# A change to a kernel

A Trainium2 kernel in raw Bass. Each change is traced through the code before it is run; then its result is given, and at the end why.

## The inputs

From the reference program:

~~~python
D_MODEL = 1024
BATCH = 1
SEQ = 512
DEPTH = 1
CHUNK = 64
EPS = 1e-6
FFN_DIM = 2816
GLA_HEADS = 4
GLA_DK = D_MODEL // 2
GLA_DV = D_MODEL
GLA_HK = GLA_DK // GLA_HEADS
GLA_HV = GLA_DV // GLA_HEADS
GLA_GK_RANK = 16
GLA_GATE_NORM = 16.0
SSM_D_INNER = 2 * D_MODEL
SSM_HEADDIM = 64
SSM_HEADS = SSM_D_INNER // SSM_HEADDIM
SSM_GROUPS = 8
SSM_HPG = SSM_HEADS // SSM_GROUPS
SSM_DSTATE = 128
SSM_CONV = 4
SSM_CONV_DIM = SSM_D_INNER + 2 * SSM_GROUPS * SSM_DSTATE
ATT_HEADS = 16
ATT_HD = D_MODEL // ATT_HEADS
ATT_W = ATT_HEADS * ATT_HD
ATT_LEFT_CHUNKS = 8
ATT_MAX_REL = 256
N_BRANCH = 3
IN_SIZES = (GLA_DK, GLA_DK, GLA_DV, GLA_DV, GLA_GK_RANK, SSM_D_INNER, SSM_CONV_DIM, SSM_HEADS, ATT_W, ATT_W, ATT_W, N_BRANCH * D_MODEL)
N_IN = sum(IN_SIZES)
kernel_name = 'hybrid_gla_ssd_chunkattn_macaron'
F32 = jnp.float32
~~~

The reference program's inputs, by name, type and shape:

~~~text
x: float32 [1, 512, 1024]
ffn1_norm: float32 [1, 1024]
ffn1_w_gate: float32 [1, 1024, 2816]
ffn1_w_up: float32 [1, 1024, 2816]
ffn1_w_down: float32 [1, 2816, 1024]
mix_norm: float32 [1, 1024]
w_in: float32 [1, 1024, 15408]
gla_w_gk: float32 [1, 16, 512]
gla_b_gk: float32 [1, 512]
gla_norm: float32 [1, 256]
ssm_conv_w: float32 [1, 4, 4096]
ssm_conv_b: float32 [1, 4096]
ssm_dt_bias: float32 [1, 32]
ssm_A_log: float32 [1, 32]
ssm_D: float32 [1, 32]
ssm_norm: float32 [1, 2048]
attn_rel_bias: float32 [1, 513, 16]
gate_bias: float32 [1, 3072]
w_branch_gla: float32 [1, 1024, 1024]
w_branch_ssm: float32 [1, 2048, 1024]
w_branch_attn: float32 [1, 1024, 1024]
w_out: float32 [1, 1024, 1024]
ffn2_norm: float32 [1, 1024]
ffn2_w_gate: float32 [1, 1024, 2816]
ffn2_w_up: float32 [1, 1024, 2816]
ffn2_w_down: float32 [1, 2816, 1024]
final_norm: float32 [1024]
~~~

## The kernel

This version passes the check below. Parts that the changes do not touch are left out, as marked.

~~~python
from contextlib import ExitStack
import numpy as np
import concourse.bass as bass
from concourse import mybir
F32 = mybir.dt.float32
F32R = mybir.dt.float32r
ALU = mybir.AluOpType
ACT = mybir.ActivationFunctionType
P = 128
T = 512
D = 1024
KT = D // P
# ... lines 13 to 20 left out
HS = NG * HPG
# ... lines 22 to 27 left out
SLAB = 1024
RING = 3
# ... lines 30 to 42 left out
N_SLABS = N_DOWN2 + 3 * KT
DOWN_K = ((0, 8), (8, 15), (15, 22))
W_SSM = 1
W_MERGE1 = W_SSM + 6 * NG
# ... lines 47 to 53 stand in the diff
C_DTB = C_ALOG + HS
NCST = C_DTB + HS
class At:
    def __init__(self, k, i=0, per=0):
        self.k, self.i, self.per = k, i, per
    def __add__(self, d):
        return At(self.k + d, self.i, self.per)
    @property
    def value(self):
        return self.k + self.per * self.i if self.per else self.k
    @property
    def slot(self):
        return self.k % RING
    @property
    def turn(self):
        return self.k // RING + ((self.per // RING) * self.i if self.per else 0)
    @property
    def free(self):
        return self.turn + 1
    @property
    def read(self):
        return self.turn + 2
ROUND = {
# ... lines 77 to 82 left out
    "vector": {
        "conv_const": 1, "group_const": 1, "group_norm": 1, "seg_ready": 1, "xdt_ready": 1, "xte_ready": 1, "cb_masked": 1,
        "m_ready": 1, "conv_done": 4, "ssm_chain": 13, "ssm_y": 4, "ssm_scaled": 2, "ssm_lo": 2,
# ... lines 86 to 98 left out
def after(name, r, j=0):
    return PER[name] * (r + 1) + j + 1
def last(name, r):
    return PER[name] * (r + 1) + PER[name] if not isinstance(r, int) or r >= 0 else PER[name]
def build(nc, a, out):
    ctx = ExitStack()
    with ctx:
# ... lines 106 to 109 left out
        UH = sb("UH", [P, KT, T], F32R, r)
        UL = sb("UL", [P, KT, T], F32R, r)
# ... lines 112 to 117 left out
        RAW = sb("RAW", [P, RING, SLAB])
# ... lines 119 to 133 left out
        WH, WL = (WH01, WH2), (WL01, WL2)
        cst = sb("cst", [P, NCST])
        ident = sb("ident", [P, P])
        ones = sb("ones", [P, P])
        upto_t = sb("upto_t", [P, P])
# ... lines 139 to 146 left out
        SC = sb("SC", [P, 32, HS])
# ... lines 148 to 175 left out
        XT = sb("XT", [P, 2, T], F32, w)
        BT = sb("BT", [P, T], F32, w)
        CT = sb("CT", [P, T], F32, w)
# ... lines 179 to 193 left out
        cum_turned = sb("cum_turned", [P, P], F32, prep)
# ... lines 195 to 248 left out
        I01 = ctx.enter_context(nc.psum_tensor("I01", [P, 2 * T], F32))
        I2 = ctx.enter_context(nc.psum_tensor("I2", [P, T], F32))
        I34 = ctx.enter_context(nc.psum_tensor("I34", [P, 2 * T], F32))
        kept_rows = nc.dram_tensor("kept_rows", (2, TT * HS, CH), F32, kind="Internal").ap()
        sems = {}
        def sem(name):
            sems[name] = ctx.enter_context(nc.semaphore(name))
            return sems[name]
        slab_landed = [sem(f"slab_landed{s}") for s in range(RING)]
        split_hi, split_lo, slab_done = sem("split_hi"), sem("split_lo"), sem("slab_done")
        g_free = [sem(f"g_free{s}") for s in range(3)]
        gate_scaled, gate_ready, gate_rms, hid_ready, hh_ready, hl_ready = (
            sem("gate_scaled"), sem("gate_ready"), sem("gate_rms"), sem("hid_ready"), sem("hh_ready"), sem("hl_ready"))
        h_updated, squared, acc_updated = sem("h_updated"), sem("squared"), sem("acc_updated")
        acc_clear = sem("acc_clear")
        norm_sums, norm_var, norm_rstd, norm_bc = (
            sem("norm_sums"), sem("norm_var"), sem("norm_rstd"), sem("norm_bc"))
        ut_ready, uh_ready, ul_ready = sem("ut_ready"), sem("uh_ready"), sem("ul_ready")
# ... lines 267 to 272 stand in the diff
        m_sum, m_final, mh_ready, ml_ready = sem("m_sum"), sem("m_final"), sem("mh_ready"), sem("ml_ready")
        out_ready, stored, last_done = sem("out_ready"), sem("stored"), sem("last_done")
        dt_act, dt_dve, dt_pe = sem("dt_act"), sem("dt_dve"), sem("dt_pe")
        rows_turned, rows_copied, rows_kept, rows_landed, decay_bounded = (
            sem("rows_turned"), sem("rows_copied"), sem("rows_kept"), sem("rows_landed"), sem("decay_bounded"))
        gk_act, gk_dve, gk_pe, gk_pool = sem("gk_act"), sem("gk_dve"), sem("gk_pe"), sem("gk_pool")
        bias_landed = [sem(f"bias_landed{s}") for s in range(2)]
        bias_masked = sem("bias_masked")
        taps = sem("taps")
        for group in ROUND.values():
            for name in group:
                sem(name)
# ... lines 285 to 292 left out
        def slab(W, n):
            o = SLAB * (n.slot % 2) + (TM_LATER if token_major(n) else 0)
            return W[n.slot // 2][:, o:o + SLAB]
        def update(c):
            bank, k = c % 2, c // 2 % 2
            return (I01, I34)[c // 4][:, bank * T + k * 256:bank * T + (k + 1) * 256]
# ... lines 299 to 305 left out
        def head_psum(e, col, width):
            if col < 2 * T:
                return (I01, I34)[e][:, col:col + width]
            return I2[:, 256 * e + col - 2 * T:256 * e + col - 2 * T + width]
        block = ctx.enter_context(nc.Block())
        @block.sync
        def _(sp):
            slabs = a["slabs"]
            def load(n):
                sp.dma_start(RAW[:, n.slot:n.slot + 1, :],
# ... lines 316 to 322 stand in the diff
            sp.wait_ge(x_landed[KT - 1], 16)
            load(At(2))
            sp.dma_start(cst[:, C_CONV:], a["cst"][:, C_CONV:]).then_inc(cst_rest, 16)
            sp.wait_ge(consts, N_CONSTS)
            for k in range(3):
                sp.dma_start(wgk_raw[32 * k:32 * k + 16, :], a["wgk"]).then_inc(wgk_landed, 16)
            with sp.Fori(1, N_SLABS // RING) as i:
                for j in range(RING):
                    n = At(j, i, RING)
                    sp.wait_ge(split_lo, n.value - (RING - 1))
                    load(n)
            for n in range(N_SLABS // RING * RING, N_SLABS):
                sp.wait_ge(split_lo, n - (RING - 1))
                load(At(n))
            for m in range(0, KT, 2):
                sp.wait_ge(out_ready, m + 2)
                sp.dma_start(out[:, m:m + 2, HALVES[0]], h[:, m:m + 2, HALVES[0]]).then_inc(stored, 16)
        @block.gpsimd
        def _(pool):
# ... lines 342 to 352 left out
            link(nc.gpsimd.memset(ident[:], 0.0))
            link(nc.gpsimd.affine_select(out=ident[:], in_=ident[:], compare_op=ALU.not_equal, fill=1.0, base=0,
                                         pattern=[[-1, P]], channel_multiplier=1))
            link(nc.gpsimd.affine_select(out=upto_t[:], in_=ones[:], compare_op=ALU.is_gt, fill=0.0, base=0,
                                         pattern=[[-1, P]], channel_multiplier=1))
            link(nc.gpsimd.memset(upto_t[CH:P, 0:CH], 0.0))
            link(nc.gpsimd.tensor_copy(after_r[:], upto_t[:]))
            link(nc.gpsimd.affine_select(out=upto_t[:], in_=ones[:], compare_op=ALU.is_ge, fill=0.0, base=0,
                                         pattern=[[1, P]], channel_multiplier=-1))
            link(nc.gpsimd.memset(upto_t[0:CH, CH:P], 0.0))
            link(nc.gpsimd.tensor_copy(causal[0:CH, :], upto_t[0:CH, 0:CH]))
            link(nc.gpsimd.tensor_copy(causal[CH:P, :], upto_t[CH:P, CH:P]))
# ... lines 365 to 394 left out
            nc.gpsimd.tensor_tensor(WGK[32:64, :], wgk_raw[32:64, :], WGK[32:64, :].bitcast(F32),
                                    ALU.subtract).then_inc(wgk_split, 1)
# ... lines 397 to 418 left out
        def _(pe):
            mm = nc.tensor.matmul
            pe.wait_ge(consts, 1)
            for _ in range(WARM):
                mm(I2[:, 0:P], ones[:], ones[:], start=True, stop=True)
            for name, k in ROUND["tensor"].items():
                pe.sem_inc(sems[name], k)
            def need_slab(n):
                pe.wait_ge(split_lo, n.value + 1)
            def blocks(dst, n, k0, k1, RH, RL, begin, end):
                ins = None
                for which, (W, R) in enumerate(((WH, RH), (WH, RL), (WL, RH))):
                    for k in range(k0, k1):
                        ins = mm(dst, slab(W, n)[:, (k - k0) * P:(k - k0 + 1) * P], R[:, k, :],
                                      start=begin and which == 0 and k == k0,
                                      stop=end and which == 2 and k == k1 - 1)
                return ins
            def fm(dst, n, RH, RL):
                need_slab(n)
# ... lines 438 to 443 stand in the diff
                which, k0 = piece // 2, piece % 2 * 4
                W, R = ((WH, RH), (WH, RL), (WL, RH))[which]
                for k in range(k0, k0 + 4):
                    ins = mm(dst, slab(W, n)[:, k * P:(k + 1) * P], R[:, k, :], start=piece == 0 and k == 0,
                             stop=piece == 5 and k == KT - 1)
                if piece == 5:
                    ins.then_inc(slab_done, 1)
            def fm_fresh(dst, n, stage, source=(UH, UL, uh_ready, ul_ready), before=None):
                RH, RL, hi_ready, lo_ready = source
                need_slab(n)
                for k in range(KT):
# ... lines 455 to 457 left out
                    mm(dst, slab(WH, n)[:, k * P:(k + 1) * P], RH[:, k, :], start=k == 0, stop=False)
                    mm(dst, slab(WL, n)[:, k * P:(k + 1) * P], RH[:, k, :], start=False, stop=False)
                    pe.wait_ge(lo_ready, 8 * stage + k + 1)
# ... lines 461 to 479 stand in the diff
                ins.then_inc(slab_done, 1)
# ... lines 481 to 491 stand in the diff
                if j == TT - 1 and which == 2:
                    ins.then_inc(slab_done, 2)
            def bank_free(wn):
                pe.wait_ge(g_free[wn.slot], wn.free)
            def bank_read(wn):
                pe.wait_ge(g_free[wn.slot], wn.read)
            def norm_total(k):
                pe.wait_ge(acc_updated, RES0 + 8 * k + 8)
                for j in range(TT):
                    ins = mm(I2[:, j:j + 1], acc[:, j * P:(j + 1) * P], ones[:, 0:1], start=True, stop=True)
                ins.then_inc(norm_sums, 1)
            def last_sums():
                pe.wait_ge(squared, 8 * 3 + KT + 1)
                for j in (0, 1):
                    ins = mm(G[:, 0, j:j + 1], sq[:, 1, 256 + j * P:256 + (j + 1) * P], ones[:, 0:1], start=False,
                             stop=True, skip_group_check=True)
                ins.then_inc(norm_sums, 1)
            def first_sums():
                pe.wait_ge(acc_updated, RES0 + 8 * 3 + KT)
                for j in (0, 1):
                    ins = mm(I2[:, j:j + 1], acc[:, j * P:(j + 1) * P], ones[:, 0:1], start=True, stop=True)
                ins.then_inc(norm_sums, 1)
                for j in (0, 1):
                    mm(G[:, 0, j:j + 1], acc[:, 256 + j * P:256 + (j + 1) * P], ones[:, 0:1], start=j == 0, stop=False,
                       skip_group_check=True)
            def keep_warm(count):
                for _ in range(count):
                    mm(I01[:, 0:P], ones[:], ones[:], start=True, stop=True)
            def spread_half(half_no):
                pe.wait_ge(norm_rstd, 4 + half_no)
                bank = (I34[:, T:2 * T], I01[:, 0:T])[half_no]
                for j in (0, 1):
                    ins = mm(bank[:, j * P:(j + 1) * P], rstd4[:, 2 * half_no + j:2 * half_no + j + 1].to_broadcast([P, P]),
                             ident[:], start=True, stop=True)
                ins.then_inc(norm_bc, 1)
            def last_half(half_no, steps):
                n0 = N_DOWN2 + 3 * (KT - 1)
                dst = (I01[:, T:T + 256], I34[:, 0:256])[half_no]
                for c, which in steps:
                    n, (k0, k1) = At(n0 + c), DOWN_K[c]
                    need_slab(n)
                    W, R = ((WH, HH), (WH, HL), (WL, HH))[which]
# ... lines 534 to 543 left out
            def ffn(f):
# ... lines 545 to 557 left out
                if f == 0:
# ... lines 559 to 567 left out
                    fm(I34[:, T:], n + 5, UH, UL)
# ... lines 569 to 572 left out
                else:
                    for piece in range(6):
                        fm_piece(G[:, (n + 1).slot, :], n + 1, UH, UL, piece)
                        if piece == 1:
# ... lines 577 to 581 left out
                def down(m, t, c, n):
                    if c == 0:
                        pe.wait_ge(h_updated, 8 * (0, 2)[f] + m + 1)
                    need_slab(n)
# ... lines 586 to 591 left out
                if f:
# ... lines 593 to 595 left out
                    steps = [(c, which) for c in range(3) for which in range(3)]
# ... lines 597 to 604 left out
            def dt_turn():
                bank_read(At(0))
                for j in range(TT):
                    ins = nc.tensor.transpose(I01[:, j * 32:(j + 1) * 32], dtv[LR_ROWS:P, j * P:(j + 1) * P],
                                              ident[LR_ROWS:P, LR_ROWS:P])
                ins.then_inc(dt_pe, 1)
# ... lines 611 to 616 stand in the diff
                    o = (T if c % 2 else 256) + 32 * (c // 2)
                    ins = mm(I34[:, o:o + 32], ones[half(c), :], SC[half(c), c // 2, :], start=True, stop=True)
                ins.then_inc(dt_pe, 1)
            def ssm_turn(g):
                pe.wait_ge(sems["conv_done"], last("conv_done", g))
                pe.wait_ge(sems["ssm_lo"], last("ssm_lo", g - 1))
                pe.wait_ge(sems["cb_masked"], last("cb_masked", g - 1))
                for j in range(TT):
                    for f in range(2):
                        nc.tensor.transpose(I01[:, j * 256 + f * P:j * 256 + (f + 1) * P],
                                            XT[:, f, j * P:(j + 1) * P], ident[:])
# ... lines 628 to 637 stand in the diff
                    ins = mm(I2[half(c), (c // 2) * CH:(c // 2 + 1) * CH], BT[:, c * CH:(c + 1) * CH],
                             CT[:, c * CH:(c + 1) * CH], start=True, stop=True)
                inc(ins, "cb_done")
                pe.wait_ge(sems["xte_ready"], after("xte_ready", g))
                pe.wait_ge(sems["xdt_ready"], after("xdt_ready", g))
                pe.wait_ge(sems["x_copied"], after("x_copied", g))
                for c in range(4):
# ... lines 645 to 651 stand in the diff
                             start=True, stop=True)
                inc(ins, "u_done")
            def ssm_intra(g):
                for j in range(TT):
                    for rr in range(HPG):
                        for s in (half(0), half(1)):
                            ins = mm(I01[s, j * 256 + rr * CH:j * 256 + (rr + 1) * CH], M[s, j, rr, :],
                                     XDT[s, j, rr * CH:(rr + 1) * CH], start=True, stop=True)
                inc(ins, "intra_done")
            def ssm_inter(g):
                pe.wait_ge(sems["ssm_chain"], last("ssm_chain", g))
                for c in range(NCH):
                    if c == NCH - 2:
                        pe.wait_ge(sems["m_ready"], after("m_ready", g))
                    ins = mm(I34[half(c), (c // 2) * 256:(c // 2 + 1) * 256], CT[:, c * CH:(c + 1) * CH],
                             SS[:, c, :], start=True, stop=True)
                inc(ins, "inter_done")
            def turn_back(src, dst, ready, g, done):
                for name in ready:
                    pe.wait_ge(sems[name], last(name, g))
                for f in range(2):
                    for j in range(TT):
                        ins = nc.tensor.transpose(dst[:, f * T + j * P:f * T + (j + 1) * P],
                                                  src[:, j, f * P:(f + 1) * P], ident[:])
                inc(ins, done)
            def project(n, wn, kinds, between):
                t = u = 0
                for kind in kinds:
                    if kind == "fm":
                        bank_free(wn + t)
                        fm(G[:, (wn + t).slot, :], n + t, NH, NL)
                        between.get(u, lambda: None)()
# ... lines 684 to 691 stand in the diff
            def output(n, wn, RH, RL):
                bank_free(wn)
                fm(G[:, wn.slot, :], n, RH, RL)
            def output_half(n, wn, half_no):
                if half_no == 0:
                    bank_free(wn)
                need_slab(n)
                blocks(G[:, wn.slot, :], n, half_no * KT, half_no * KT + KT, SH, SL, half_no == 0,
                       half_no == 1).then_inc(slab_done, 1)
            def output_part(n, wn, k0, k1, RH, RL, begin, end, block0=0):
                for which, (W, R) in enumerate(((WH, RH), (WH, RL), (WL, RH))):
                    for k in range(k0, k1):
                        b = block0 + k - k0
                        ins = mm(G[:, wn.slot, :], slab(W, n)[:, b * P:(b + 1) * P], R[:, k, :],
                                 start=begin and which == 0 and k == k0, stop=end and which == 2 and k == k1 - 1)
# ... lines 707 to 712 left out
            bank_free(wn)
            for piece in range(6):
                fm_piece(G[:, wn.slot, :], n, UH, UL, piece)
                if piece == 0:
                    norm_spread(1)
            bank_free(wn + 1)
            fm(G[:, (wn + 1).slot, :], n + 1, UH, UL)
            dt_turn()
            for t in (2, 3):
                bank_free(wn + t)
                fm(G[:, (wn + t).slot, :], n + t, UH, UL)
            bank_free(wn + 4)
            bank_free(wn + 5)
            for j in range(TT):
                tm_tile(n + 4, wn + 4, j, source=(UH, UL))
            dt_sums()
            pe.wait_ge(uh_ready, 24)
# ... lines 730 to 736 stand in the diff
                    0: lambda: ssm_turn(i), 1: lambda: ssm_cb_u(i), 3: lambda: (ssm_inter(i), ssm_intra(i)),
                    7: lambda: turn_back(Y, I01, ("ssm_scaled", "ssm_scaled_act"), i, "ssm_turned")})
            g = NG - 1
            n, wn = At(N_MERGE1), At(W_MERGE1)
            output(n, wn, NH, NL)
            ssm_turn(g)
            output_half(n + 1, wn + 1, 0)
            ssm_cb_u(g)
            output(n + 2, wn + 2, NH, NL)
            ssm_inter(g)
            ssm_intra(g)
            output_half(n + 3, wn + 3, 0)
            need_slab(n + 4)
            output_part(n + 4, wn + 1, KT, 2 * KT - 2, SH, SL, False, False)
            turn_back(Y, I01, ("ssm_scaled", "ssm_scaled_act"), g, "ssm_turned")
            need_slab(n + 5)
# ... lines 753 to 756 left out
            for hd in range(HG):
                dst = (I01[:, 0:T], I01[:, T:], I34[:, 0:T], I34[:, T:])[hd]
                ins = mm(dst, WGK[:, hd * P:(hd + 1) * P], LR[:], start=True, stop=True)
# ... lines 760 to 768 left out
            def gla_a(hd):
                pe.wait_ge(sems["gla_qh"], after("gla_qh", hd))
                bank_read(At(W_GLA + 6 * hd + 3))
                for c in range(NCH):
                    ins = mm(I2[half(c), (c // 2) * CH:(c // 2 + 1) * CH], KH[:, c * CH:(c + 1) * CH],
# ... lines 774 to 776 left out
                for j in range(TT):
                    ins = nc.tensor.transpose(I34[:, j * P:(j + 1) * P], KT_[:, j * P:(j + 1) * P], ident[:])
# ... lines 779 to 856 left out
            def att_pieces(q, begin, end):
                for k in range(begin, end):
# ... lines 859 to 865 left out
                    else:
                        n, wn = At(N_ATT + 6 * q + 4), At(W_ATT + 6 * q + 4)
                        if k == 24:
                            bank_free(wn)
                            bank_free(wn + 1)
# ... lines 871 to 873 left out
            for begin, end, then in (
                    (0, 6, lambda: gla_a(hd)), (6, 10, lambda: gla_u(hd)), (10, 18, lambda: gla_o(hd)),
                    (18, 28, lambda: turn_back(GO, I34, ("gla_o_ready",), hd, "gla_turned"))):
# ... lines 877 to 882 left out
            def merge2_piece(k):
                kind, n, wn = MERGE2_HEAD[k // 6][1], At(N_MERGE2 + k // 6), At(W_MERGE2 + k // 6)
                if k % 6 == 0:
                    bank_free(wn)
# ... lines 887 to 898 left out
            bank_free(wn)
            need_slab(n)
# ... lines 901 to 908 left out
            for m in range(1, KT):
                pe.wait_ge(h_updated, 8 + m + 1)
                fm(I01[:, (m % 2) * T:(m % 2 + 1) * T], At(N_OUT + m), MH, ML)
# ... lines 912 to 918 stand in the diff
            for m in range(X_BY_ACT):
                act.dma_start(h[:, m, :], a["x"][:, m, :]).then_inc(x_landed[m], 16)
            act.preload_act_table_set("silu_and_others")
# ... lines 922 to 926 left out
            def hi(n):
                if isinstance(n.value, int) and n.value >= N_SLABS:
                    return
                act.wait_ge(slab_landed[n.slot], 16 * n.turn + 16)
                if n.k >= RING:
                    act.wait_ge(slab_done, n.value - RING + 1)
                nc.scalar.copy(slab(WH, n), RAW[:, n.slot, :]).then_inc(split_hi, 1)
            def raw_hi(m, stage):
                k = (0, 1, None, 2)[stage]
                if k == 0:
                    act.wait_ge(x_landed[m], 16)
                else:
                    act.wait_ge(h_updated, RES0 + 8 * (k - 1) + m + 1)
                A(UH[:, bass.ds(m, 1), :].rearrange("p a t -> p (a t)"), h[:, bass.ds(m, 1), :].rearrange("p a t -> p (a t)"),
                  ACT.Copy, scale=cst[:, bass.ds((C_N1, C_NM, C_N2)[k] + m, 1)]).then_inc(uh_ready, 1)
# ... lines 942 to 953 left out
            def ffn(f):
# ... lines 955 to 957 left out
                def tile(ft, n, t, weights=True):
# ... lines 959 to 965 left out
                    nc.scalar.copy(HH[:, bass.ds(ft, 1), :].rearrange("p a t -> p (a t)"),
# ... lines 967 to 978 left out
                def down(m, n, t):
                    hi(n + 3)
                    hi(n + 4)
                    if f == 0:
                        act.wait_ge(acc_updated, 8 + m + 1)
                        raw_hi(m, 1)
# ... lines 985 to 1002 left out
            def dt_exp():
                act.wait_ge(cst_rest, 16)
                act.wait_ge(dt_dve, DT_ABS)
                A(dtw[:, 2, :], dtw[:, 1, :], ACT.Exp, scale=-1.0).then_inc(dt_act, 1)
# ... lines 1007 to 1013 stand in the diff
            def rows_load(g):
                for s in range(2):
                    row = kept_rows[s].rearrange("(j h) t -> j h t", h=HS)[:, bass.ds(HPG * g, HPG), :]
                    act.dma_start(cum_rows[half_rows(s), :].rearrange("p (j c) -> p j c", j=TT),
                                  row.rearrange("j r t -> j (r t)").unsqueeze(0).to_broadcast([CH, TT, HPG * CH])
                                  ).then_inc(rows_landed, 16)
# ... lines 1020 to 1025 left out
            def decay_exps():
                act.wait_ge(dt_pe, 2)
                flat = SC[:].rearrange("p r h -> p (r h)")
                nc.scalar.copy(flat[:, 24 * HS:28 * HS], I34[:, 0:128]).then_inc(dt_act, 1)
                A(flat[:, 12 * HS:16 * HS], I34[:, 0:128], ACT.Exp).then_inc(dt_act, 1)
                A(flat[:, 8 * HS:12 * HS], I34[:, 128:256], ACT.Exp).then_inc(dt_act, 1)
                for odd, src in enumerate((I34[:, 256:384], I34[:, T:T + 128])):
                    A(SC[:, 16 + odd:24:2, :], src.rearrange("p (c h) -> p c h", h=HS), ACT.Exp).then_inc(dt_act, 1)
            def conv_begin(p, t, n, wn, weights=True):
# ... lines 1035 to 1037 left out
                else:
                    act.wait_ge(slab_done, n.value + 1)
                act.wait_ge(sems["conv_const"], after("conv_const", p))
                act.wait_ge(sems["conv_done"], after("conv_done", p, t - 2))
# ... lines 1042 to 1051 left out
            def raw_z(n, wn):
                act.wait_ge(slab_done, n.value + 2)
# ... lines 1054 to 1061 left out
            def z_tanh(p, n, wn):
                act.wait_ge(slab_done, n.value + 2)
                act.wait_ge(sems["conv_done"], last("conv_done", p))
# ... lines 1065 to 1067 left out
            def ssm_copy_exp(g, n=None):
                act.wait_ge(sems["xb_turned"], after("xb_turned", g))
                act.wait_ge(sems["ssm_y"], last("ssm_y", g - 1))
                act.wait_ge(sems["group_norm"], after("group_norm", g))
                for rr in range(HPG):
                    ins = A(XD[:, :, rr * CH:(rr + 1) * CH],
                            I01[:].rearrange("p (j c) -> p j c", j=TT)[:, :, rr * CH:(rr + 1) * CH], ACT.Copy,
                            scale=ggrp[:, 2 + rr:3 + rr])
                inc(ins, "x_copied")
                act.wait_ge(sems["u_done"], last("u_done", g - 1))
                inc(nc.scalar.copy(BK[:].rearrange("p j c -> p (j c)"), I2[:]), "b_copied")
                if n is not None:
                    hi(n)
            def squares(src, dump, dst, name, g, scale=1.0):
                for j in range(TT):
                    act.wait_ge(sems[name], after(name, g, j - 1))
                    inc(A(dump[:], src(j), ACT.Square, scale=scale, accum_out=dst[:, j:j + 1]), name)
# ... lines 1085 to 1097 left out
            ssm_norm_cols = [ggrp[:, f:f + 1] for f in range(2)]
            gla_norm_cols = [cst[:, C_GN + f:C_GN + f + 1] for f in range(2)]
            def gate_tanh(wn, slot, n, col):
                act.wait_ge(slab_done, n.value + 1)
# ... lines 1102 to 1113 stand in the diff
                    hi(At(2))
            ffn(0)
            act.preload_act_table_set("exp_and_others")
            hi(At(N_SMALL + 3))
            hi(At(N_SMALL + 4))
            for m in range(KT):
# ... lines 1120 to 1122 left out
                nc.scalar.copy(NH[:, m, :], un[:, m, :]).then_inc(uh_ready, 1)
# ... lines 1124 to 1127 left out
            def ssm_first():
# ... lines 1129 to 1131 left out
                nc.scalar.copy(LR[:], dtv[0:LR_ROWS, :]).then_inc(lr_split, 1)
                conv_tanh(0, 0, wn)
                hi(n + 5)
                hi(n + 6)
                conv_begin(0, 2, n + 2, wn + 2)
                conv_tanh(0, 1, wn + 1)
# ... lines 1138 to 1155 stand in the diff
                    if first and t == 0:
                        hi(n + 3)
                    else:
                        conv_begin(p, t, n + t, wn + t, t > 0)
                    if t == 0 and not first:
                        ssm_copy_exp(inner, n + 3)
                    if first and t == 1:
                        decays_bound(0)
                        rows_load(1)
# ... lines 1165 to 1170 left out
                if not_last:
                    rows_load(p + 1)
# ... lines 1173 to 1185 left out
            ssm_copy_exp(g)
# ... lines 1187 to 1218 left out
            def gla_proj(p, n, wn, inner):
                act.wait_ge(slab_done, n.value + 1)
                act.wait_ge(sems["gla_qt"], last("gla_qt", p - 1))
                nc.scalar.copy(QR[:], G[:, wn.slot, :]).then_inc(g_free[wn.slot], 1)
# ... lines 1223 to 1227 left out
                act.wait_ge(slab_done, n.value + 3)
# ... lines 1229 to 1236 left out
                act.wait_ge(slab_done, n.value + 4)
                hi(n + 6)
                act.wait_ge(slab_done, n.value + 6)
# ... lines 1240 to 1258 left out
            def att_out(q, t, n, wn):
                act.wait_ge(slab_done, n.value + t + 1)
# ... lines 1261 to 1264 left out
            def att_v(q, n, wn):
                act.wait_ge(slab_done, n.value + 6)
# ... lines 1267 to 1356 left out
        def _(dve):
# ... lines 1358 to 1366 left out
            def lo(n):
                if isinstance(n.value, int) and n.value >= N_SLABS:
                    return
                dve.wait_ge(split_hi, n.value + 1)
                V.tensor_tensor(slab(WL, n), RAW[:, n.slot, :], slab(WH, n).bitcast(F32),
                                ALU.subtract).then_inc(split_lo, 1)
# ... lines 1373 to 1379 left out
            def raw_lo(m, stage):
                dve.wait_ge(uh_ready, 8 * stage + m + 1)
                col = (C_N1, C_NM, None, C_N2)[stage]
                V.scalar_tensor_tensor(tile_of(UL, m), tile_of(h, m), cst[:, bass.ds(col + m, 1)],
                                       tile_of(UH, m).bitcast(F32), ALU.mult, ALU.subtract).then_inc(ul_ready, 1)
            def norm_rms(k):
                dve.wait_ge(norm_sums, k + 1)
                V.tensor_scalar(var4[:, 0:TT], I2[:, 0:TT], 1.0 / D, EPS, ALU.mult, ALU.add).then_inc(norm_var, 1)
            def take_rms(k):
                dve.wait_ge(norm_bc, k + 1)
                V.tensor_copy(rms[:], I34[:, 0:T]).then_inc(rms_ready, 1)
# ... lines 1391 to 1410 left out
            def residual(m, k, n, bank, scale):
                dve.wait_ge(slab_done, n.value + 1)
                V.scalar_tensor_tensor(tile_of(h, m), I01[:, bank * T:(bank + 1) * T], scale, tile_of(h, m),
                                       ALU.mult, ALU.add).then_inc(h_updated, 1)
            def ffn(f):
                n0, nd = (N_FFN1, N_DOWN1) if f == 0 else (N_FFN2, N_DOWN2)
                def tile(ft, n, t):
                    first = isinstance(ft, int) and ft == 0
# ... lines 1419 to 1429 left out
                    dve.wait_ge(slab_done, n.value + 1)
# ... lines 1431 to 1434 left out
                    dve.wait_ge(slab_done, n.value + 2)
                    V.tensor_tensor(hid[:, t, :], up, hid[:, t, :], ALU.mult).then_inc(hid_ready, 1)
                    dve.wait_ge(hh_ready, FT * f + ft + 1)
                    V.tensor_tensor(tile_of(HL, ft), hid[:, t, :], tile_of(HH, ft).bitcast(F32),
                                    ALU.subtract).then_inc(hl_ready, 1)
# ... lines 1440 to 1483 left out
            def dt_reciprocal():
                dve.wait_ge(dt_act, 1)
# ... lines 1486 to 1488 left out
            def dt_softplus():
# ... lines 1490 to 1504 left out
                dve.wait_ge(dt_act, 2)
# ... lines 1506 to 1508 left out
            def dt_to_end():
                dve.wait_ge(dt_act, 7)
                te = SC[:, 8:12, :].rearrange("p j h -> p (j h)")
                V.tensor_tensor(te, te, SC[:, 4:8, :].rearrange("p j h -> p (j h)"), ALU.mult).then_inc(dt_dve, 1)
                V.memset(SS[:, 0, :], 0.0).then_inc(dt_dve, 1)
                dve.wait_ge(dt_dve, DA_READY + 2)
            def raw_evict(t, n, wn):
                dve.wait_ge(slab_done, n.value + 1)
                V.tensor_tensor(raw_x(t), G[:, wn.slot, :], rms[:], ALU.mult).then_inc(g_free[wn.slot], 1)
            def norm_mixer():
# ... lines 1519 to 1521 left out
                def scaled_lo(m):
                    dve.wait_ge(uh_ready, 16 + m + 1)
                    V.tensor_tensor(NL[:, m, :], un[:, m, :], NH[:, m, :].bitcast(F32),
                                    ALU.subtract).then_inc(ul_ready, 1)
# ... lines 1526 to 1555 left out
                V.tensor_tensor(LR[64:LR_ROWS, :], dtv[64:LR_ROWS, :], LR[64:LR_ROWS, :].bitcast(F32),
                                ALU.subtract).then_inc(lr_ready, 1)
# ... lines 1558 to 1591 left out
            def conv_silu(p, t):
# ... lines 1593 to 1598 left out
                dst = (XT[:, 0, :], XT[:, 1, :], BT[:], CT[:])[t]
                inc(V.scalar_tensor_tensor(dst, TH[:, t % 2, :], 1.0, CV[:, t % 2, :], ALU.add, ALU.mult), "conv_done")
# ... lines 1601 to 1645 left out
            def ssm_y(g):
# ... lines 1647 to 1649 left out
                inc(V.tensor_tensor(heads(yf), heads(I34[:]), rows(3), ALU.mult), "ssm_y")
# ... lines 1651 to 1662 left out
            def evict_lo(src, dH, dL, k0, scale, hi_name, g, name):
                for f in range(2):
                    dve.wait_ge(sems[hi_name], after(hi_name, g, f))
                    inc(V.scalar_tensor_tensor(tile_of(dL, k0 + f), src[:, f * T:(f + 1) * T], scale[f],
                                               tile_of(dH, k0 + f).bitcast(F32), ALU.mult, ALU.subtract), name)
            def take_output(wn, gate_wn, n, slot, nt):
                dve.wait_ge(g_free[gate_wn.slot], gate_wn.read)
                dve.wait_ge(slab_done, n.value + 1)
                dst = gate_th[:, slot, :] if nt is None else tile_of(merged, nt)
                V.scalar_tensor_tensor(dst, gate_th[:, slot, :], 1.0, G[:, wn.slot, :],
                                       ALU.add, ALU.mult).then_inc(g_free[wn.slot], 1)
            def merge2_part(nt, kind, n, wn, gate_wn):
# ... lines 1675 to 1681 left out
                if kind == 3:
                    dve.wait_ge(mh_ready, nt + 1)
                    V.scalar_tensor_tensor(tile_of(ML, nt), tile_of(merged, nt), 0.5, tile_of(MH, nt).bitcast(F32),
                                           ALU.mult, ALU.subtract).then_inc(ml_ready, 1)
                lo(n + 3)
            def merge2_head(k):
                nt, kind = MERGE2_HEAD[k]
                gate = MERGE2_HEAD.index((nt, kind - kind % 2))
                merge2_part(nt, kind, At(N_MERGE2 + k), At(W_MERGE2 + k), At(W_MERGE2 + gate))
# ... lines 1691 to 1701 stand in the diff
            for m in range(2, KT):
                accumulate(m, 0, m % 4)
                if m == 3:
# ... lines 1705 to 1722 left out
            def first_z():
                for s in range(2):
                    z = ZS[:, 2 * s:2 * s + 2, :]
                    dve.wait_ge(sems["z_tanh"], after("z_tanh", 0, s))
                    V.scalar_tensor_tensor(z, Y[:, 2 * s:2 * s + 2, :], 1.0, z, ALU.add, ALU.mult).then_inc(z_gated, 1)
                dve.wait_ge(z_gated, 2)
            def ssm_round(p, n, wn, inner):
                first = isinstance(p, int)
                if not first:
# ... lines 1732 to 1742 stand in the diff
                        ssm_m(inner)
# ... lines 1744 to 1752 stand in the diff
                z_silu(p, wn + 4)
                lo(n + 7)
                evict_lo(I01, SH, SL, 2 * inner, ssm_norm_cols, "ssm_hi", inner, "ssm_lo")
# ... lines 1756 to 1784 left out
            for hd in range(HG):
                src = (I01[:, 0:T], I01[:, T:], I34[:, 0:T], I34[:, T:])[hd]
# ... lines 1787 to 1800 left out
            for hd in range(HG):
                dve.wait_ge(gk_act, 2 * hd + 2)
                V.scalar_tensor_tensor(TB[:, hd % 2, :], BB[:, hd, :], 0.0, EX[:, hd, :], ALU.min,
                                       ALU.subtract).then_inc(gk_dve, 1)
# ... lines 1805 to 1812 left out
            def gla_proj(p, n, wn, inner):
# ... lines 1814 to 1830 left out
                dve.wait_ge(slab_done, n.value + 4)
# ... lines 1832 to 1898 left out
            def att_qk_lo(q, t):
                n, wn = At(N_ATT + 6 * q + t), At(W_ATT + 6 * q + t)
                kind, f = t % 2, t // 2
                dve.wait_ge(slab_done, n.value + 1)
                dve.wait_ge(sems["att_qk_hi"], after("att_qk_hi", q, t))
                V.scalar_tensor_tensor((AQL, AKL)[kind][:, f, :], G[:, wn.slot, :], (ATT_SCALE, 1.0)[kind],
                                       (AQH, AKH)[kind][:, f, :].bitcast(F32), ALU.mult,
                                       ALU.subtract).then_inc(g_free[wn.slot], 1)
# ... lines 1907 to 1923 left out
            evict_lo(I34, GH, GL, 2 * hd, gla_norm_cols, "gla_hi", hd, "gla_lo")
            for q in range(NQ):
                n = At(N_ATT + 6 * (q + 1))
                for f in range(2):
# ... lines 1928 to 1942 left out
                    elif q + 1 == NQ:
# ... lines 1944 to 1952 left out
            for m in range(KT):
                residual(m, 2, At(N_OUT + m), m % 2, 1.0)
                raw_lo(m, 3)
                lo(At(N_OUT + m + 3))
                accumulate(m, 2, m % 2)
# ... lines 1958 to 1964 stand in the diff
P_OFF = {3: 0, 2: 512, 0: 896, 1: 1024}
def score_order():
    starts = []
    for e, tiles in enumerate(((3, 2, 1, 0), (1, 3, 2, 0))):
        at = 0
        for i in tiles:
            for which in range(3):
                starts.append((at, e, i, which))
                at += (i + 1) * P
    return tuple((e, i, which) for at, e, i, which in sorted(starts, key=lambda s: s[:2]))
# ... lines 1975 to 1980 left out
def tm_slabs(w):
    t = w.reshape(2, 4, P, -1, 256).transpose(3, 0, 2, 1, 4)
    return np.ascontiguousarray(t).reshape(-1, P, SLAB)
def down_slabs(w):
    t = fm_slabs(w)
    out = np.zeros((t.shape[0], 3, P, SLAB), np.float32)
    for c, (k0, k1) in enumerate(DOWN_K):
        out[:, c, :, 0:(k1 - k0) * P] = t[:, :, k0 * P:k1 * P]
    return out.reshape(-1, P, SLAB)
def interleave(*parts):
    return np.concatenate(parts, axis=1).reshape(-1, P, SLAB)
def lay_out(i):
# ... lines 1993 to 2000 left out
    gate = fm_slabs(gates).reshape(3, KT, 1, P, SLAB)
    def rounds(s, n):
        return s.reshape(n, -1, P, SLAB)
    xb = fm_slabs(xbc)
    aq_s, ak_s = rounds(fm_slabs(aq), NQ), rounds(fm_slabs(ak), NQ)
    ws = fm_slabs(i["w_branch_ssm"][0]).reshape(KT, P, 2, SLAB).transpose(0, 2, 1, 3)
# ... lines 2007 to 2024 left out
    slabs = np.concatenate(stream)
# ... lines 2026 to 2062 left out
~~~

## The check

Each version is built for the chip and then run in the instruction-level simulator with its race detector on. The run must end, and the outputs must be finite and agree with the reference within bounds. A version can fail by a data race, a semaphore race, a deadlock, NaN or inf, wrong values, a read of memory that it has not written, or a refusal by the build. The simulator fills memory that was never written with NaN and refuses most reads of bytes that still belong to an earlier tile.

## Change 1, to the kernel above

~~~diff
--- before.py
+++ after.py
@@ -47,7 +47,7 @@
 W_GLA = W_MERGE1 + 2 * KT
 W_ATT = W_GLA + 6 * HG
 W_MERGE2 = W_ATT + 6 * NQ
-AHEAD = 1
+FIRST_PIECE = 2
 MERGE2_HEAD = ((0, 0), (0, 1), (0, 2), (1, 0), (1, 1), (1, 2), (0, 3), (1, 3))
 C_N1, C_NM, C_N2, C_NF, C_GN, C_GB, C_GATE, C_CONV, C_GRP = 0, 8, 16, 24, 32, 34, 38, 64, 224
 C_ALOG = C_GRP + 6 * NG
@@ -267,6 +267,8 @@
         rms_ready, raw_taps, z_scaled, z_gated = (
             sem("rms_ready"), sem("raw_taps"), sem("z_scaled"), sem("z_gated"))
         x_landed = [sem(f"x_landed{m}") for m in range(KT)]
+        first_landed, first_hi, first_lo, second_hi = (
+            sem("first_landed"), sem("first_hi"), sem("first_lo"), sem("second_hi"))
         cst_landed, cst_rest, wgk_landed, wgk_split, lr_split = (
             sem("cst_landed"), sem("cst_rest"), sem("wgk_landed"), sem("wgk_split"), sem("lr_split"))
         consts, half_bias, lr_ready = sem("consts"), sem("half_bias"), sem("lr_ready")
@@ -316,7 +318,9 @@
                              slabs[bass.ds(n.value, 1)].rearrange("s p c -> p s c")
                              ).then_inc(slab_landed[n.slot], 16)
             sp.dma_start(cst[:, 0:C_CONV], a["cst"][:, 0:C_CONV]).then_inc(cst_landed, 16)
-            load(At(0))
+            cut = FIRST_PIECE * P
+            sp.dma_start(RAW[:, 0, 0:cut], slabs[0, :, 0:cut]).then_inc(first_landed, 16)
+            sp.dma_start(RAW[:, 0, cut:SLAB], slabs[0, :, cut:SLAB]).then_inc(slab_landed[0], 16)
             for m in range(X_BY_ACT, KT):
                 sp.dma_start(h[:, m, :], a["x"][:, m, :]).then_inc(x_landed[m], 16)
             load(At(1))
@@ -438,6 +442,8 @@
                 blocks(dst, n, 0, KT, RH, RL, True, True).then_inc(slab_done, 1)
             def fm_piece(dst, n, RH, RL, piece, fresh=False):
                 if fresh and piece == 0:
+                    pe.wait_ge(second_hi, 1)
+                if fresh and piece == 1:
                     pe.wait_ge(split_hi, n.value + 1)
                 if piece == (4 if fresh else 0):
                     need_slab(n)
@@ -461,19 +467,17 @@
                     ins = mm(dst, slab(WH, n)[:, k * P:(k + 1) * P], RL[:, k, :], start=False, stop=k == KT - 1)
                 ins.then_inc(slab_done, 1)
             def fm_first(dst, n):
-                pe.wait_ge(split_hi, n.value + 1)
-                for k in range(AHEAD):
+                for k in range(KT):
+                    if k == 0:
+                        pe.wait_ge(first_hi, 1)
+                    elif k == FIRST_PIECE:
+                        pe.wait_ge(split_hi, n.value + 1)
                     pe.wait_ge(uh_ready, k + 1)
                     mm(dst, slab(WH, n)[:, k * P:(k + 1) * P], UH[:, k, :], start=k == 0, stop=False)
-                for k in range(AHEAD):
-                    pe.wait_ge(ul_ready, k + 1)
-                    mm(dst, slab(WH, n)[:, k * P:(k + 1) * P], UL[:, k, :], start=False, stop=False)
-                need_slab(n)
-                for k in range(AHEAD):
-                    mm(dst, slab(WL, n)[:, k * P:(k + 1) * P], UH[:, k, :], start=False, stop=False)
-                for k in range(AHEAD, KT):
-                    pe.wait_ge(uh_ready, k + 1)
-                    mm(dst, slab(WH, n)[:, k * P:(k + 1) * P], UH[:, k, :], start=False, stop=False)
+                    if k == 0:
+                        pe.wait_ge(first_lo, 1)
+                    elif k == FIRST_PIECE:
+                        need_slab(n)
                     mm(dst, slab(WL, n)[:, k * P:(k + 1) * P], UH[:, k, :], start=False, stop=False)
                     pe.wait_ge(ul_ready, k + 1)
                     ins = mm(dst, slab(WH, n)[:, k * P:(k + 1) * P], UL[:, k, :], start=False, stop=k == KT - 1)
@@ -481,11 +485,12 @@
             def tm_tile(n, wn, j, thirds=range(3), source=(NH, NL)):
                 if j == 0 and thirds[0] == 0:
                     need_slab(n)
-                    need_slab(n + 1)
                 dst = G[:, (wn + j // 2).slot, (j % 2) * 256:(j % 2 + 1) * 256]
                 for which in thirds:
                     U, W = ((source[0], WH), (source[1], WH), (source[0], WL))[which]
                     for k in range(KT):
+                        if j == 0 and which == 0 and k == 4:
+                            need_slab(n + 1)
                         ins = mm(dst, U[:, k, j * P:(j + 1) * P],
                                  slab(W, n + k // 4)[:, (k % 4) * 256:(k % 4 + 1) * 256],
                                  start=which == 0 and k == 0, stop=which == 2 and k == KT - 1)
@@ -611,6 +616,7 @@
             def dt_sums():
                 pe.wait_ge(dt_dve, DA_READY)
                 da = SC[:, 0:4, :].rearrange("p j h -> p (j h)")
+                mm(I34[:, 640:768], da, upto_t[:], start=True, stop=True).then_inc(rows_turned, 1)
                 mm(I34[:, 0:128], upto_t[:], da, start=True, stop=True)
                 mm(I34[:, 128:256], after_r[:].bitcast(F32), da, start=True, stop=True)
                 for c in range(NCH):
@@ -628,10 +634,6 @@
                 for j in range(TT):
                     ins = nc.tensor.transpose(I2[:, j * P:(j + 1) * P], BT[:, j * P:(j + 1) * P], ident[:])
                 inc(ins, "xb_turned")
-            def rows_turn():
-                pe.wait_ge(dt_act, 7)
-                nc.tensor.transpose(I34[:, 0:P], SC[:, 24:28, :].rearrange("p j h -> p (j h)"),
-                                    ident[:]).then_inc(rows_turned, 1)
             def ssm_cb_u(g):
                 pe.wait_ge(sems["b_copied"], after("b_copied", g))
                 for c in range(NCH):
@@ -645,7 +647,6 @@
                     ins = mm(update(c), BK[half(c), c // 2, :], XTE[half(c), c // 2, :],
                              start=True, stop=True)
                 inc(ins, "u_done")
-                pe.wait_ge(rows_copied, 1)
                 pe.wait_ge(sems["ssm_y"], after("ssm_y", g - 1, 0))
                 for c in range(4, 7):
                     ins = mm(update(c), BK[half(c), c // 2, :], XTE[half(c), c // 2, :],
@@ -684,8 +685,9 @@
                         t, u = t + 1, u + 1
                     else:
                         bank_free(wn + t)
-                        bank_free(wn + t + 1)
                         for j in range(TT):
+                            if j == 2:
+                                bank_free(wn + t + 1)
                             tm_tile(n + t, wn + t, j)
                             between.get(u + j, lambda: None)()
                         t, u = t + 2, u + 4
@@ -730,7 +732,7 @@
             pe.wait_ge(ul_ready, 24)
             SSM_KINDS = ("fm", "fm", "fm", "fm", "tm")
             project(At(N_SSM + 6), At(W_SSM + 6), SSM_KINDS, {
-                0: lambda: (ssm_turn(0), rows_turn()), 1: lambda: ssm_cb_u(0), 3: lambda: (ssm_inter(0), ssm_intra(0)),
+                0: lambda: ssm_turn(0), 1: lambda: ssm_cb_u(0), 3: lambda: (ssm_inter(0), ssm_intra(0)),
                 7: lambda: turn_back(Y, I01, ("ssm_scaled", "ssm_scaled_act"), 0, "ssm_turned")})
             with pe.Fori(1, NG - 1) as i:
                 project(At(N_SSM + 6, i, 6), At(W_SSM + 6, i, 6), SSM_KINDS, {
@@ -912,7 +914,7 @@
             ffn(1)
             keep_warm(4)
             last_sums()
-            keep_warm(7)
+            keep_warm(5)
             spread_half(1)
         @block.scalar
         def _(act):
@@ -1007,7 +1009,7 @@
                 A(minus_a[:], cst[:, C_ALOG:C_ALOG + HS], ACT.Exp).then_inc(dt_act, 1)
             def rows_keep():
                 act.wait_ge(rows_turned, 1)
-                nc.scalar.copy(cum_turned[:], I34[:, 0:P]).then_inc(rows_copied, 1)
+                nc.scalar.copy(cum_turned[:], I34[:, 640:640 + P]).then_inc(rows_copied, 1)
                 act.wait_ge(rows_copied, 1)
                 act.dma_start(kept_rows.rearrange("s q t -> q s t"),
                               cum_turned[:].rearrange("q (s t) -> q s t", t=CH)).then_inc(rows_kept, 16)
@@ -1102,12 +1104,18 @@
                 A(gate_th[:, slot, :], G[:, wn.slot, :], ACT.Tanh, bias=half_gate_bias[:, bass.ds(col, 1)],
                   scale=0.5).then_inc(g_free[wn.slot], 1)
             act.wait_ge(cst_landed, 16)
-            for m in range(AHEAD):
+            cut = FIRST_PIECE * P
+            raw_hi(0, 0)
+            act.wait_ge(first_landed, 16)
+            nc.scalar.copy(slab(WH, At(0))[:, 0:cut], RAW[:, 0, 0:cut]).then_inc(first_hi, 1)
+            raw_hi(1, 0)
+            act.wait_ge(slab_landed[0], 16)
+            nc.scalar.copy(slab(WH, At(0))[:, cut:SLAB], RAW[:, 0, cut:SLAB]).then_inc(split_hi, 1)
+            for m in range(2, KT):
                 raw_hi(m, 0)
-            hi(At(0))
-            for m in range(AHEAD, KT):
-                raw_hi(m, 0)
-            hi(At(1))
+            act.wait_ge(slab_landed[1], 16)
+            nc.scalar.copy(slab(WH, At(1))[:, 0:T], RAW[:, 1, 0:T]).then_inc(second_hi, 1)
+            nc.scalar.copy(slab(WH, At(1))[:, T:SLAB], RAW[:, 1, T:SLAB]).then_inc(split_hi, 1)
             for m in range(KT):
                 square(m, 0, m % 4)
                 if m == 3:
@@ -1138,18 +1146,17 @@
                 conv_begin(0, 3, n + 3, wn + 3)
                 hi(n + 7)
                 conv_tanh(0, 2, wn + 2)
+                rows_keep()
                 decay_exps()
                 conv_tanh(0, 3, wn + 3)
+                act.wait_ge(rows_kept, 16)
+                rows_load(0)
                 conv_begin(1, 0, n + 6, wn + 6, False)
                 raw_z(n + 4, wn + 4)
-                rows_keep()
-                act.wait_ge(sems["conv_done"], last("conv_done", 0))
+                ssm_copy_exp(0, n + 8)
                 for s in range(2):
                     act.wait_ge(z_scaled, 2 * s + 2)
                     inc(A(Y[:, 2 * s:2 * s + 2, :], ZS[:, 2 * s:2 * s + 2, :], ACT.Tanh, scale=0.5), "z_tanh")
-                ssm_copy_exp(0, n + 8)
-                act.wait_ge(rows_kept, 16)
-                rows_load(0)
             def ssm_round(p, n, wn, inner, not_last=True):
                 first = isinstance(p, int) and p == 1
                 for t in range(4):
@@ -1691,11 +1698,18 @@
             dve.wait_ge(cst_landed, 16)
             V.tensor_scalar(half_gate_bias[:], cst[:, C_GATE:C_GATE + 3 * KT], 0.5, None,
                             ALU.mult).then_inc(half_bias, 1)
-            for m in range(AHEAD):
+            cut = FIRST_PIECE * P
+            raw_lo(0, 0)
+            dve.wait_ge(first_hi, 1)
+            V.tensor_tensor(slab(WL, At(0))[:, 0:cut], RAW[:, 0, 0:cut], slab(WH, At(0))[:, 0:cut].bitcast(F32),
+                            ALU.subtract).then_inc(first_lo, 1)
+            raw_lo(1, 0)
+            dve.wait_ge(split_hi, 1)
+            V.tensor_tensor(slab(WL, At(0))[:, cut:SLAB], RAW[:, 0, cut:SLAB], slab(WH, At(0))[:, cut:SLAB].bitcast(F32),
+                            ALU.subtract).then_inc(split_lo, 1)
+            for m in range(2, KT):
                 raw_lo(m, 0)
-            lo(At(0))
-            for m in range(AHEAD, KT):
-                raw_lo(m, 0)
+            dve.wait_ge(second_hi, 1)
             lo(At(1))
             dve.wait_ge(squared, 2)
             V.tensor_tensor(acc[:], sq[:, 0, :], sq[:, 1, :], ALU.add).then_inc(acc_updated, 2)
@@ -1732,11 +1746,14 @@
                     conv_consts(p)
                     group_norm(inner)
                 for t in range(4):
+                    if t == 2 and first:
+                        lo(n + 5)
                     if t or not first:
                         conv_taps(p, t, n + t, wn + t)
                     if t == 0 and not first:
                         ssm_x(inner)
-                    lo(n + t + 3)
+                    if t != 2 or not first:
+                        lo(n + t + 3)
                     if t == 1:
                         ssm_cb(inner)
                         ssm_chain(inner)
@@ -1744,9 +1761,9 @@
                     conv_silu(p, t)
                     if t == 0 and first:
                         decay_logs(0)
-                    if t == 1 and first:
-                        first_z()
                     if t == 2:
+                        if first:
+                            first_z()
                         ssm_y(inner)
                 decay_logs(p)
                 ssm_scale(inner)
@@ -1958,7 +1975,7 @@
             ffn(1)
 N_CONSTS = 13
 DT_ABS, DA_READY = 2, 18
-WARM = 13
+WARM = 11
 X_BY_ACT = 2
 HALVES = (slice(0, 256), slice(256, T))
 GK_EVICTED = 2 * HG
~~~

### Trace

1. The hunks in order.
- `FIRST_PIECE = 2` replaces `AHEAD`; `cut` = 256.
- New semaphores `first_landed`, `first_hi`, `first_lo`, `second_hi`.
- SP: slab 0 loads as columns 0:256 (`first_landed`) and 256:1024 (`slab_landed[0]`).
- `fm_piece` fresh: piece 0 waits `second_hi`, piece 1 waits `split_hi`.
- `fm_first`: per-k loop with new waits.
- `tm_tile`: `need_slab(n + 1)` moves to j 0, which 0, k 4.
- `dt_sums`: new matmul into `I34[:, 640:768]`, incrementing `rows_turned`.
- `rows_turn` removed, with its `dt_act` wait.
- `ssm_cb_u`: `rows_copied` wait removed.
- `project`: `bank_free(wn + t + 1)` moves to j 2.
- `keep_warm` 7 to 5, `WARM` 13 to 11.
- `rows_keep` reads `I34[:, 640:768]`.
- ACT start: slabs 0 and 1 copied in pieces.
- `ssm_first`: `rows_keep`, `rows_load(0)`, `ssm_copy_exp` move earlier; a `conv_done` wait is removed.
- DVE start: lo of slab 0 in pieces; a `second_hi` wait.
- DVE `ssm_round`: `lo(n + 5)` and `first_z` move.

2. Slab 0. Each DMA has its own semaphore, counted to 16. ACT waits `first_landed` 16 before copying 0:256 and `slab_landed[0]` 16 before 256:1024. `slab_landed[0]` still gets one increment for slab 0, so `hi(At(3))` waiting 16·1+16 = 32 holds. The reload of RAW slot 0 waits `split_lo` ≥ 3−2 = 1, incremented by the DVE subtract of 256:1024. That subtract follows `wait_ge(split_hi, 1)`, which follows ACT's two copies in the ScalarE queue, strict FIFO as the Trainium skill, PSUM — Partial Sum Buffer, states; DVE's read of 0:256 sits earlier in its own FIFO. Closed by that `split_lo` wait.

3. `fm_first`. k = 0: `first_hi` covers WH columns 0:256, `first_lo` covers WL 0:256, so k = 1 (128:256) is covered as well. k = 2: `split_hi` 1 and `split_lo` 1 cover the remainder. k = 7: `uh_ready` 8, `ul_ready` 8. Does a cycle form? ACT: raw_hi 0, copy, raw_hi 1, copy, raw_hi 2..7 waits only on DMAs. DVE waits only on ACT and, at `cst_landed`, on a DMA. `start` at k = 0 only, `stop` at k = 7, one `slab_done`. No cycle.

4. Slab 1. Piece 0 is which 0, k 0..3, WH columns 0:512 = 0:T, met by `second_hi`. Piece 1 is k 4..7, columns 512:1024, waits `split_hi` ≥ 2. `split_hi` gets exactly one increment per slab, as before. `lo(At(1))` waits `second_hi` and `split_hi` 2. Covered.

5. `tm_tile`. At j 0, which 0, k 0..3 read slab n; k = 4 is the first read of slab n+1, and the wait precedes it. With `thirds` split, which 0 at j 0 still meets k = 4. In `project`, j 0,1 write slot `wn + t`, j 2,3 slot `wn + t + 1`; the moved `bank_free` precedes j = 2. Both hold.

6. The new matmul. lhsT `da` is [128, 4·32 = 128], rhs `upto_t` [128,128], fp32 in SBUF, output 128 columns in PSUM: out[q, t] = Σs da[s,q]·upto_t[s,t], the transpose of `mm(I34[:, 0:128], upto_t, da)`, which is what `rows_turn` produced. `da` is covered by `dt_dve` ≥ `DA_READY`. Columns 640:768 lie in bank 1 of I34 (512:1024), clear of the odd-chunk outputs at o = 512, 544, 576, 608 to 640. Values are right.

7. Who else touches bank 1 after `rows_turned` fires? `rows_turned` is incremented by the first matmul of `dt_sums`. PE continues without a wait: two matmuls into bank 0, then the loop c = 0..7, where c = 1, 3, 5, 7 write `I34[:, 512:544]` up to `I34[:, 608:640]`. lhsT `ones[half(c), :]` has 128 columns, so each writes all 128 partitions of bank 1. `dt_pe` reaches 2 only at c = 7. ACT's `rows_keep` waits `rows_turned` ≥ 1 only and then reads `I34[:, 640:768]` on all 128 partitions of bank 1. It now stands before `decay_exps`, which holds the `wait_ge(dt_pe, 2)`. Does anything earlier on ACT order it behind those matmuls? `conv_begin(0, 3, n + 3, wn + 3)`, with p = 0, waits on `g_free`, which DVE's `raw_evict` raises after slab n+3, which PE finishes before the tm tiles and `dt_sums`, and on DVE's `conv_const` and `conv_done`; `hi(n + 7)` waits `slab_done` ≥ n+5, met by the tm tiles, also before `dt_sums`. The body of `conv_tanh` is left out. No printed wait orders the ACT read against PE's writes at c = 1..7. The Trainium skill, PSUM — Partial Sum Buffer, states that a PE write and a ScalarE read in one bank and quadrant collide even at disjoint columns. If ACT is already waiting on `rows_turned`, the copy starts while PE still has ten matmuls to run, four of them in bank 1. This is an unordered bank conflict.

8. The removed `rows_copied` wait. `update(4..6)` write I34 columns 0:256, 512:768 (c = 5, covering 640:768) and 256:512. `ssm_cb_u(0)` waits `b_copied`, incremented in `ssm_copy_exp(0)`, which ACT now issues after `rows_keep` and its own `wait_ge(rows_copied, 1)`. Closed through `b_copied`. The removed `dt_act` 7 wait guarded the `decay_exps` reads of I34; those precede `ssm_copy_exp` on ACT too, and `xte_ready` follows.

9. `rows_load(0)` follows `wait_ge(rows_kept, 16)`, so DRAM `kept_rows` is written first. Whether `cum_rows` or `cum_turned` share bytes with a tile still live at the earlier point rests on allocation lines left out.

10. The removed `conv_done` wait before the tanh into `Y`. `ssm_copy_exp(0)` now precedes it and waits `xb_turned`, which PE increments after `wait_ge(conv_done, last("conv_done", 0))` in `ssm_turn`. Order kept. Cycle check: `ssm_turn(0)` needs slab n+6 split, `hi(n + 6)` is issued earlier; `ssm_copy_exp` ends with `hi(n + 8)`, waiting `slab_done` ≥ n+6, met by the tm tiles.

11. DVE reorder, first round (n' = N_SSM+6). `lo(n' + 5)` now precedes `conv_taps` at t = 2, once only, so `split_lo` counts keep order. It needs `hi(n' + 5)` on ACT, issued inside `conv_begin(1, 2)` after waiting `conv_done` `after(p, 0)`, given by `conv_silu(1, 0)` earlier; the rest of `conv_begin` is left out. `first_z` waits `z_tanh`, which ACT now issues after `ssm_copy_exp(0)` and before its round 1; it still precedes `ssm_y(0)`. No printed cycle appears. The `WARM` and `keep_warm` counts touch only warm-up matmuls.

12. Weighing. Steps 2–6 and 8–11 close on printed lines or rest on omitted ones. Step 7 leaves one fault: ACT reads bank 1 of I34 after `rows_turned` alone while PE writes that bank with no ordering. The bytes are disjoint, so detection depends on the bank check and on ACT arriving early; a pass remains possible if ACT lags. The forecast is a PSUM bank conflict at `rows_keep`.

Verdict before the run: it fails with a data race (chance of passing: 42 in 100).

### Result

The version failed with a data race.

~~~text
PsumBankConflict: PSUM bank conflict (core 0): Activation READ(I34) and the earlier PE WRITE(I34) both use PSUM bank 7, partitions 0-31, and nothing orders them: the earlier instruction is PE instruction #1842 and engine Activation is only synchronized with PE instructions through #1832.
Prior Instruction I-1146 :  PE Matmult out=[dt.float32@I34_set+608:[[1024, 128], [1, 32]]] in=[dt.float32@SC_set+65632:[[1024, 64], [1, 32]], dt.float32@ones_set+8192:[[128, 64], [1, 128]]] start_tensor_calc=True stop_tensor_calc=True tile_size=(64, 128) tile_position=(64, 0)  update:S[dt_pe]++1
Current Instruction I-6668 : ACT TensorCopy wait:S[rows_turned]>=1 out=[dt.float32@cum_turned_set:[[128, 128], [1, 128]]] in=[dt.float32@I34_set+640:[[1024, 128], [1, 128]]]  update:S[rows_copied]++1
~~~

## Trying a fix

Step 7 found this. I-1146 is the c = 7 matmul of `dt_sums`, PE #1842, writing from I34 column 608; I-6668 is the `rows_keep` copy from column 640. Activation is ordered only through #1832, ten matmuls earlier, so the copy also needs `dt_pe` at 2.

~~~diff
--- before.py
+++ after.py
@@ -1010,4 +1010,5 @@
             def rows_keep():
                 act.wait_ge(rows_turned, 1)
+                act.wait_ge(dt_pe, 2)
                 nc.scalar.copy(cum_turned[:], I34[:, 640:640 + P]).then_inc(rows_copied, 1)
                 act.wait_ge(rows_copied, 1)
~~~

`dt_pe` gets one increment in `dt_turn` and its second on the last matmul of `dt_sums`, so the copy follows every write to the bank. `decay_exps` waits for the same count directly afterwards, and PE needs nothing from `rows_keep` before reaching it, so no cycle or new count arises. The remaining risk is a second fault in the moved `ssm_copy_exp`, `rows_load(0)` or `first_z`, which partly rest on left-out lines. Chance of passing: 85 in 100.

The patched version passed the check.

The run confirms that the wait on `dt_pe` removes the conflict and that no second fault shows; it was not run on a chip. It cures the fault, since c = 7 is that bank's last write in `dt_sums`. The copy now waits for all ten matmuls after the new one, which this order of the matmuls requires, since c = 7 is the last of them. The forecast's "follows every write to the bank" is too wide: `update(5)` writes it later, behind `b_copied`. The new matmul could instead be issued after the loop, with `rows_turned` on it; that version was not run.

## Why change 1 failed

The rule that decides the case comes from the Trainium skill, PSUM — Partial Sum Buffer: PSUM is guarded by bank and quadrant, not by address. Before the change `decay_exps` read I34 only after `dt_pe` ≥ 2, and `rows_turn` wrote it only after `dt_act` ≥ 7, so `rows_turned` could not fire while the loop still ran. On a chip (not run), an overlap would raise `PSUM_COLLISION` and could corrupt `cum_turned`.

The trace in hindsight. Step 7 decided it, by the right cause. One claim of step 12 is shown false: that detection depends on ACT arriving early and that a pass remains possible if ACT lags. The message faults the missing order itself, whenever the copy happens to run.

The result settles one doubt. The left-out body of `conv_tanh` gives no ordering against these matmuls, since Activation is synchronized only through #1832. Steps 9 and 11 rested on left-out lines, as did step 8's "`xte_ready` follows"; the patched version keeps that code unchanged and passed in the simulator. The trace named no second fault.

To carry over. When a matmul output is moved into spare columns of a PSUM tensor and its reader waits on that matmul alone, list every later PE write into the same 512-column bank and the same 32-partition quadrants up to the point where PE waits for that reader. Disjoint columns do not separate them; another bank, other quadrants or a wait on the last such write does. Accesses to that bank and quadrant by a third engine need an order against the reader in the same way.
